# A change to a kernel

A Trainium2 kernel in Tile. Each change is traced through the code before it is run; then its result is given, and at the end why.

## The inputs

From the reference program:

~~~python
D_MODEL = 1024
BATCH = 1
SEQ = 2048
DEPTH = 1
CTX_LEN = 256
GRID_W = 64
CHUNK = 128
ROWS_PER_CHUNK = CHUNK // GRID_W
GM_HEADS = 8
GM_HEAD_DIM = 128
GM_WIDTH = GM_HEADS * GM_HEAD_DIM
SSD_HEADS = 16
SSD_HEAD_DIM = 64
SSD_WIDTH = SSD_HEADS * SSD_HEAD_DIM
SSD_STATE = 128
SSD_GROUPS = 2
SSD_HPG = SSD_HEADS // SSD_GROUPS
SSD_CONV = 5
SSD_CHUNK = 128
CONV_CH = SSD_WIDTH + 2 * SSD_GROUPS * SSD_STATE
SSD_IN_WIDTH = SSD_WIDTH + CONV_CH + 2 * SSD_HEADS
MIX_WIDTH = GM_WIDTH + SSD_WIDTH
IN_WIDTH = 2 * GM_WIDTH + SSD_IN_WIDTH
FFN_HIDDEN = -(-8 * D_MODEL // (3 * 256)) * 256
N_MOD = 6
EPS = 1e-6
kernel_name = "hybrid_gmlp_ssd_dit_block"
_first_inputs = setup_inputs
_narrow_inputs = setup_inputs
~~~

The reference program's inputs, by name, type and shape:

~~~text
x: float32 [1, 2048, 1024]
c: float32 [1, 1024]
ctx: float32 [1, 256, 1024]
c_ctx: float32 [1024]
w_ada: float32 [1, 1024, 6144]
b_ada: float32 [1, 6144]
norm1_w: float32 [1, 1024]
w_in: float32 [1, 1024, 4640]
gm_norm_w: float32 [1, 1024]
gm_ws: float32 [1, 8, 128, 128]
gm_bs: float32 [1, 8, 128]
conv_w: float32 [1, 5, 1536]
conv_b: float32 [1, 1536]
ssd_A_log: float32 [1, 2, 16]
ssd_dt_bias: float32 [1, 2, 16]
ssd_D: float32 [1, 16]
ssd_norm_w: float32 [1, 1024]
w_out: float32 [1, 2048, 1024]
norm2_w: float32 [1, 1024]
ffn_w13: float32 [1, 1024, 5632]
ffn_w2: float32 [1, 2816, 1024]
final_norm_w: float32 [1024]
~~~

## The kernel

This version passes the check below. Parts that the changes do not touch are left out, as marked.

~~~python
from contextlib import ExitStack
import concourse.bass as bass
import concourse.tile as tile
from concourse import bass_utils, mybir
from concourse._compat import with_exitstack
F32 = mybir.dt.float32
F32R = mybir.dt.float32r
I32 = mybir.dt.int32
AF = mybir.ActivationFunctionType
ALU = mybir.AluOpType
PSUM = bass.MemoryType.PSUM
P = 128
D = 1024
KT = D // P
SEQ = 2048
CTX = 256
NCH = SEQ // P
NCC = CTX // P
TB = 512
# ... lines 20 to 36 stand in the diff
HID = 2816
NJ = HID // P
EPS = 1e-6
GELU_C = 0.7978845608028654
GELU_A = 0.044715
U_XBC = 0
# ... lines 43 to 46 left out
U_F = U_O + 16
# ... lines 48 to 61 left out
C_ID = 512
C_N = 640
R_X = 0
R_B = 512
R_C = 640
R_WF = 768
# ... lines 68 to 74 stand in the diff
    keep = ctx.enter_context(tc.tile_pool(name="keep", bufs=1))
# ... lines 76 to 82 stand in the diff
    pss = ctx.enter_context(tc.tile_pool(name="pss", bufs=4, space=PSUM))
# ... lines 84 to 93 stand in the diff
        return sp.tile([P, 64], F32, name="sml", tag="sml")
    def mmp():
        return psm.tile([P, TB], F32, name="mmp", tag="mmp")
    def smp():
# ... lines 98 to 105 stand in the diff
    fscr = [tc.dram_tile([1, 4 * 32 * P], F32, name=f"fscr{i}") for i in range(4)]
    hscr = [tc.dram_tile([P, D], F32, name=f"hscr{i}") for i in range(NCH)]
    zscr = [tc.dram_tile([P, D], F32, name=f"zscr{i}") for i in range(NCH)]
    mscr = [tc.dram_tile([P, SEQ], F32, name=f"mscr{i}") for i in range(8)]
    gmscr = [tc.dram_tile([P, SEQ], F32, name=f"gmscr{i}") for i in range(8)]
    sscr = [tc.dram_tile([D, TB], F32, name=f"sscr{i}") for i in range(4)]
    rscr = [tc.dram_tile([1, TB], F32, name=f"rscr{i}") for i in range(4)]
    r2scr = [tc.dram_tile([1, TB], F32, name=f"r2scr{i}") for i in range(4)]
    x2scr = [tc.dram_tile([P, SEQ], F32, name=f"x2scr{i}") for i in range(8)]
    vec = keep.tile([P, V_N], F32, name="vec")
    DMA.dma_start(vec, vecs)
    cc_sb = keep.tile([P, KT, 2], F32, name="cc_sb")
    DMA.dma_start(cc_sb, cc)
    ident = keep.tile([P, P], F32, name="ident")
    DMA.dma_start(ident, csts[:, C_ID:C_ID + P])
    ones = keep.tile([P, P], F32, name="ones")
    V.memset(ones, 1.0)
    eps_t = keep.tile([P, 1], F32, name="eps_t")
    V.memset(eps_t, EPS)
    m_sb = keep.tile([P, 48, 2], F32, name="m_sb")
    a1 = keep.tile([P, KT, 2], F32, name="a1")
    a2 = keep.tile([P, KT], F32, name="a2")
    sc_t = keep.tile([P, KT, 2], F32, name="sc_t")
    S.activation(sc_t, cc_sb, AF.Tanh, scale=0.5)
    V.scalar_tensor_tensor(out=sc_t, in0=sc_t, scalar=1.0, in1=cc_sb, op0=ALU.add, op1=ALU.mult)
# ... lines 131 to 144 left out
        V.tensor_tensor(out=m_sb[:, 0:16, :], in0=pt[:, :32].rearrange("p (a b) -> p a b", b=2),
                        in1=bc(vec[:, V_BADA:V_BADA + 16].rearrange("p (a o) -> p a o", o=1), 2), op=ALU.add)
# ... lines 147 to 163 left out
        V.tensor_tensor(out=m_sb[:, 16:48, 0], in0=mr[:, :, 0], in1=mr[:, :, 1], op=ALU.add)
        V.tensor_tensor(out=m_sb[:, 16:48, 0], in0=m_sb[:, 16:48, 0], in1=vec[:, V_BADA + 16:V_BADA + 48], op=ALU.add)
        V.scalar_tensor_tensor(out=a2, in0=m_sb[:, 32:40, 0], scalar=1.0, in1=vec[:, V_N2:V_N2 + 8], op0=ALU.add, op1=ALU.mult)
# ... lines 167 to 171 left out
    for _ in range(2):
        for j0 in range(0, NJ, JG):
# ... lines 174 to 187 left out
    def load_unit(u):
        eng = G if u >= U_F else V
        st = ws.tile([P, D], F32, name="ws", tag="ws")
        DMA.dma_start(st, wall[u])
        hi = wp.tile([P, D], F32R, name="whi", tag="whi")
        lo = wp.tile([P, D], F32R, name="wlo", tag="wlo")
        S.copy(hi, st)
        eng.tensor_tensor(out=lo, in0=st, in1=hi.bitcast(F32), op=ALU.subtract)
# ... lines 196 to 202 left out
    def newton(ms, w):
# ... lines 204 to 206 left out
        V.tensor_scalar(out=yi, in0=ms.bitcast(I32), scalar1=1, scalar2=None, op0=ALU.arith_shift_right)
        V.tensor_scalar(out=yi, in0=yi, scalar1=-1, scalar2=0x5F3759DF, op0=ALU.mult, op1=ALU.add)
        for _ in range(3):
            V.tensor_tensor(out=a, in0=y, in1=y, op=ALU.mult)
            V.scalar_tensor_tensor(out=a, in0=a, scalar=-0.5, in1=ms, op0=ALU.mult, op1=ALU.mult)
            V.scalar_tensor_tensor(out=y, in0=a, scalar=1.5, in1=y, op0=ALU.add, op1=ALU.mult)
        return y
    def rstd_of(ps, n, mk):
        rb, t = mk(), mk()
        S.activation(rb[:, :n], ps[:, :n], AF.Ln, scale=1.0 / D, bias=eps_t)
        S.activation(rb[:, :n], rb[:, :n], AF.Exp, scale=-0.5)
        V.scalar_tensor_tensor(out=t[:, :n], in0=rb[:, :n], scalar=-0.5 / D, in1=rb[:, :n], op0=ALU.mult, op1=ALU.mult)
        V.scalar_tensor_tensor(out=t[:, :n], in0=ps[:, :n], scalar=EPS * D, in1=t[:, :n], op0=ALU.add, op1=ALU.mult)
        V.scalar_tensor_tensor(out=rb[:, :n], in0=t[:, :n], scalar=1.5, in1=rb[:, :n], op0=ALU.add, op1=ALU.mult)
        return rb
    def rstd_bcast(xs, n, mk):
        ps = smp()
        for k in range(KT):
            sq = mk()
            S.activation(sq[:, :n], xs[k][:, :n], AF.Square)
            PE.matmul(ps[:, :n], lhsT=ones, rhs=sq[:, :n], start=(k == 0), stop=(k == KT - 1))
        return rstd_of(ps, n, mk)
    def sq_acc(acc, x, mk):
        sq = mk()
        S.activation(sq[:, :TB], x, AF.Square)
        if acc is None:
            return sq
        G.tensor_tensor(out=acc[:, :TB], in0=acc[:, :TB], in1=sq[:, :TB], op=ALU.add)
# ... lines 235 to 242 stand in the diff
        acc = None
        for k in range(KT):
            t = mk()
            DMA.dma_start(t[:, :TB], xT[k * P:(k + 1) * P, tb * TB:(tb + 1) * TB])
            acc = sq_acc(acc, t[:, :TB], mk)
            yield
        rstd_store(acc, rscr[tb], mk)
        yield
    def load_rb(src, mk):
# ... lines 252 to 263 stand in the diff
            t = xin()
            DMA.dma_start(t[:, :TB], xT[k * P:(k + 1) * P, tb * TB:(tb + 1) * TB])
            h = actt()
# ... lines 267 to 285 stand in the diff
        in1=bc(vec[:, V_N1:V_N1 + 8].rearrange("p (a o) -> p a o", o=1), 2), op0=ALU.add, op1=ALU.mult)
    cw = cst.tile([P, 12, 6], F32, name="cw")
    V.tensor_scalar(out=cw[:, :, 0:5], in0=vec[:, V_CW:V_CW + 60].rearrange("p (a b) -> p a b", b=5),
                    scalar1=0.5, scalar2=None, op0=ALU.mult)
    V.tensor_scalar(out=cw[:, :, 5], in0=vec[:, V_CB:V_CB + 12], scalar1=0.5, scalar2=None, op0=ALU.mult)
    masks = cst.tile([P, C_ID], F32, name="masks")
    DMA.dma_start(masks, csts[:, 0:C_ID])
    row = cst.tile([P, 80], F32, name="row")
    DMA.dma_start(row, rows.broadcast_to([P, 80]))
    WDN = (KT - 1) * 32 + P
    wd_hi = cst.tile([P, WDN], F32R, name="wd_hi")
    wd_lo = cst.tile([P, WDN], F32R, name="wd_lo")
    wd = ws.tile([P, D], F32, name="ws", tag="ws")[:, :WDN]
    G.memset(wd[:, KT * 32:], 0.0)
    DMA.dma_start(wd[:, :KT * 32], wdt)
    S.copy(wd_hi, wd)
    V.tensor_tensor(out=wd_lo, in0=wd, in1=wd_hi.bitcast(F32), op=ALU.subtract)
    negA = cst.tile([P, 32], F32, name="negA")
    S.activation(negA, row[:, 32:64], AF.Exp)
    V.tensor_scalar(out=negA, in0=negA, scalar1=-1.0, scalar2=None, op0=ALU.mult)
    NT = NCH + NCC
# ... lines 307 to 310 left out
    ddt = cst.tile([P, NT, 32], F32, name="ddt")
    tot = cst.tile([P, NT, 32], F32, name="tot")
    halo = cst.tile([P, 12, 2], F32, name="halo")
    def dt_block(c0, stat):
        nch = sum(n for n, _ in stat) // P
        ps = smp()
        i = 0
        for n, xs in stat:
# ... lines 319 to 329 left out
        V.tensor_tensor(out=v3(r), in0=v3(ps), in1=row[:, 0:32].rearrange("p (o b) -> p o b", o=1).broadcast_to([P, nch, 32]), op=ALU.add)
# ... lines 331 to 334 left out
        V.scalar_tensor_tensor(out=dt, in0=v3(r), scalar=0.0, in1=v3(e), op0=ALU.max, op1=ALU.add)
        a = r
        V.tensor_tensor(out=v3(a), in0=dt, in1=negA.rearrange("p (o b) -> p o b", o=1).broadcast_to([P, nch, 32]), op=ALU.mult)
# ... lines 338 to 343 left out
        cs = slice(c0, c0 + nch)
        V.tensor_copy(acs[:, cs, :], v3(pi))
        V.tensor_scalar(out=nacs[:, cs, :], in0=acs[:, cs, 16:32], scalar1=-1.0, scalar2=None, op0=ALU.mult)
        for q in range(2):
            pq = smp()
            c4 = c0 + q * 4
            PE.transpose(out=pq[:, :P], in_=acs[:, c4:c4 + 4, :].rearrange("p a b -> p (a b)"), identity=ident)
            t = tma()
            S.copy(t[:, :P], pq[:, :P])
            DMA.dma_start(fscr[c4 // 4].rearrange("o (r x) -> (o r) x", x=P), t[:, :P])
        S.activation(eac[:, cs, :], v3(pi), AF.Exp)
        S.activation(ddt[:, cs, :], v3(px), AF.Exp)
        V.tensor_tensor(out=ddt[:, cs, :], in0=ddt[:, cs, :], in1=dt, op=ALU.mult)
        S.activation(tot[:, cs, :], v3(pt), AF.Exp)
    def conv(raw, ch, n):
        acc = tma()
        S.activation(acc[:, :n], raw[:, 0:n], AF.Identity, scale=cw[:, ch, 0:1], bias=cw[:, ch, 5:6])
        for j in range(1, 5):
            V.scalar_tensor_tensor(out=acc[:, :n], in0=raw[:, j:j + n], scalar=cw[:, ch, j:j + 1], in1=acc[:, :n],
                                   op0=ALU.mult, op1=ALU.add)
        th = tma()
        S.activation(th[:, :n], acc[:, :n], AF.Tanh)
        V.scalar_tensor_tensor(out=acc[:, :n], in0=th[:, :n], scalar=1.0, in1=acc[:, :n], op0=ALU.add, op1=ALU.mult)
        return acc
    def to_tok(o, n, q, ch):
# ... lines 369 to 377 stand in the diff
                      t[:, :n].rearrange("p (c x) -> p c x", x=P))
# ... lines 379 to 390 stand in the diff
                if ch < 10:
                    to_tok(o, TB, q, ch)
                if ch in (8, 9):
                    bt[j] = o
                if ch >= 10:
                    g = ch - 10
# ... lines 397 to 406 stand in the diff
                                        in1=masks[:, m:m + P].rearrange("p (o x) -> p o x", o=1).broadcast_to([P, 4, P]), op=ALU.mult)
# ... lines 408 to 414 stand in the diff
            rc = None
            if hc is not None:
                psc = mmp()
                cs = slice(256, 258) if ch >= 10 else slice(0, 258)
                mm3(psc[:, cs], [(hi[:, k * P:(k + 1) * P], lo[:, k * P:(k + 1) * P], hc[k][:, 0, cs], hc[k][:, 1, cs]) for k in range(KT)])
                S.copy(raws[0][:, 0:2], psc[:, 256:258])
                if ch < 10:
                    rc = tmp()
                    S.copy(rc[:, 2:258], psc[:, 0:256])
                    G.memset(rc[:, 0:2], 0.0)
                    G.memset(rc[:, 258:260], 0.0)
            else:
                G.memset(raws[0][:, 0:2], 0.0)
            for j in range(2):
                ps = mmp()
                mm3(ps, [(hi[:, k * P:(k + 1) * P], lo[:, k * P:(k + 1) * P], hs[j][k][:, 0, :], hs[j][k][:, 1, :]) for k in range(KT)])
                S.copy(raws[j][:, 2:514], ps)
                if j == 0:
                    G.tensor_copy(raws[1][:, 0:2], raws[0][:, 512:514])
                    if blk == 1:
                        G.tensor_copy(halo[:, ch, :], raws[0][:, 2:4])
                else:
                    G.tensor_copy(raws[0][:, 514:516], raws[1][:, 2:4])
                    if blk == 1:
                        G.memset(raws[1][:, 514:516], 0.0)
# ... lines 440 to 449 stand in the diff
        V.scalar_tensor_tensor(out=s[:, :TB], in0=s[:, :TB], scalar=1.0, in1=ps, op0=ALU.add, op1=ALU.mult)
        S.activation(s[:, :TB], s[:, :TB], AF.Tanh, scale=GELU_C)
        V.scalar_tensor_tensor(out=s[:, :TB], in0=s[:, :TB], scalar=1.0, in1=ps, op0=ALU.add, op1=ALU.mult)
        return s
    def stat_terms(hs, c, us, off):
        j, cc_ = divmod(c, 4)
        cs = slice(cc_ * P, (cc_ + 1) * P)
        r = []
        for k in range(KT):
            hi, lo = us[k // 2]
            fs = slice((k % 2) * TB, (k % 2 + 1) * TB)
            r.append((hs[j][k][:, 0, cs], hs[j][k][:, 1, cs], hi[:, fs], lo[:, fs]))
        return r
    def proj_u(blk, hs):
        for h0 in range(0, 8, 2):
            us = [unit(U_U + h0), unit(U_U + h0 + 1)]
            for j in range(2):
                ts_ = slice((blk * 2 + j) * TB, (blk * 2 + j + 1) * TB)
                for i, (hi, lo) in enumerate(us):
                    m = tmp()
                    DMA.dma_start(m[:, :TB], mscr[h0 + i][:, ts_])
                    ps = mmp()
                    mm3(ps, [(hi[:, k * P:(k + 1) * P], lo[:, k * P:(k + 1) * P], hs[j][k][:, 0, :], hs[j][k][:, 1, :]) for k in range(KT)])
# ... lines 473 to 476 left out
    def proj_v(blk, hs):
        def mixing(hh, j, vh):
            ts_ = slice((blk * 2 + j) * TB, (blk * 2 + j + 1) * TB)
            for h in range(4):
                hd = hh * 4 + h
                gw = sp.tile([P, 2, P], F32, name="gw", tag="gw", bufs=2)
                DMA.dma_start(gw[:, 0, :], gmw[:, hd * P:(hd + 1) * P])
                DMA.dma_start(gw[:, 1, :], gmb[:, hd * P:(hd + 1) * P].broadcast_to([P, P]))
                ps = smp()
                for c in range(4):
                    PE.matmul(ps[:, c * P:(c + 1) * P], lhsT=vh[c][:, h * P:(h + 1) * P], rhs=gw[:, 0, :], start=True, stop=True)
                m = tmp()
                V.scalar_tensor_tensor(out=m[:, :TB].rearrange("p (c x) -> p c x", x=P), in0=ps.rearrange("p (c x) -> p c x", x=P),
                                       scalar=vec[:, V_GN + hd:V_GN + hd + 1], in1=gw[:, 1:2, :].broadcast_to([P, 4, P]),
                                       op0=ALU.mult, op1=ALU.add)
                DMA.dma_start(mscr[hd][:, ts_], m[:, :TB])
        prev = None
        for hh in range(2):
            us = [unit(U_V + hh * 4 + i) for i in range(4)]
            for j in range(2):
                vh = []
                for c in range(4):
                    ps = mmp()
                    mm3(ps, stat_terms(hs, j * 4 + c, us, 0))
                    v = gelu2(ps, xin)
                    sq = tmp()
                    ms = sml()[:, :4]
                    for h in range(4):
                        S.activation(sq[:, h * P:(h + 1) * P], v[:, h * P:(h + 1) * P], AF.Square, accum_out=ms[:, h:h + 1])
                    V.tensor_scalar(out=ms, in0=ms, scalar1=1.0 / P, scalar2=4 * EPS, op0=ALU.mult, op1=ALU.add)
                    r = newton(ms, 4)
                    G.tensor_tensor(out=v[:, :TB].rearrange("p (a b) -> p a b", b=P), in0=v[:, :TB].rearrange("p (a b) -> p a b", b=P),
                                    in1=bc(r.rearrange("p (a o) -> p a o", o=1), P), op=ALU.mult)
                    vh.append(v)
                    if c == 1 and prev is not None:
# ... lines 512 to 519 stand in the diff
            us = [unit(U_Z + g * 4 + i) for i in range(4)]
            for c in range(8):
                ps = mmp()
                mm3(ps, stat_terms(hs, c, us, 0))
                t = tmp()
                S.activation(t[:, :TB], ps, AF.Tanh, scale=0.5)
                V.scalar_tensor_tensor(out=t[:, :TB], in0=t[:, :TB], scalar=1.0, in1=ps, op0=ALU.add, op1=ALU.mult)
                DMA.dma_start(zscr[blk * 8 + c][:, g * TB:(g + 1) * TB], t[:, :TB])
                yield
    def state_in(rc, g, ci, d):
        xd = tma()
        o = d * 16 + g * 8
        G.tensor_tensor(out=xd[:, :TB].rearrange("p (a b) -> p a b", b=HD),
# ... lines 533 to 540 stand in the diff
        if h is None:
            hn = pool.tile([P, TB], F32, name=f"h{d}{g}", tag=f"h{d}{g}")
            V.tensor_copy(hn, ps)
            return hn
        o = d * 16 + g * 8
        t = tma()
        G.tensor_tensor(out=t[:, :TB].rearrange("p (a b) -> p a b", b=HD), in0=h.rearrange("p (a b) -> p a b", b=HD),
                        in1=bc(tot[:, ci, o:o + 8].rearrange("p (a o) -> p a o", o=1), HD), op=ALU.mult)
        V.tensor_tensor(out=h, in0=t[:, :TB], in1=ps, op=ALU.add)
        return h
    hst = {}
    def load_rec(pool, ci, g, full):
        rc = pool.tile([P, R_N], F32, name="rec_sb", tag="rec_sb")
        w = R_N if full else R_C
        DMA.dma_start(rc[:, :w], rec[ci // 4][g][ci % 4][:, :w])
        return rc
    def ssd_ctx(rp, hp):
        for g in range(2):
            c0, c1 = load_rec(rp, 16, g, False), load_rec(rp, 17, g, False)
            for d, order in ((0, ((16, c0), (17, c1))), (1, ((17, c1), (16, c0)))):
                h = None
                for ci, rc in order:
                    h = state_step(hp, rc, g, ci, d, h)
                hst[(d, g)] = h
                yield
    def ssd_bwd(rp, hp, chunks):
        for c in chunks:
            for g in range(2):
                DMA.dma_start(hscr[c][:, g * TB:(g + 1) * TB], hst[(1, g)])
                if c > 0:
# ... lines 571 to 579 stand in the diff
            fb, bb = tma()[:, :TB], tma()[:, :TB]
            o = ((c % 4) * 32 + h0) * P
            DMA.dma_start(fb, fscr[c // 4][:, o:o + TB].broadcast_to([P, TB]))
            DMA.dma_start(bb, fscr[c // 4][:, o + 16 * P:o + 16 * P + TB].broadcast_to([P, TB]))
            A = tma()[:, :TB]
            for e in range(4):
                es = slice(e * P, (e + 1) * P)
                h = h0 + e
                S.activation(bb[:, es], bb[:, es], AF.Identity, bias=nacs[:, c, h:h + 1])
                V.scalar_tensor_tensor(out=fb[:, es], in0=fb[:, es], scalar=acs[:, c, h:h + 1], in1=bb[:, es], op0=ALU.subtract, op1=ALU.min)
                S.activation(A[:, es], rc[:, R_WF:R_WF + P], AF.Copy, scale=dt_sb[:, c, h:h + 1])
                V.scalar_tensor_tensor(out=A[:, es], in0=rc[:, R_WB:R_WB + P], scalar=dt_sb[:, c, 16 + h:17 + h], in1=A[:, es], op0=ALU.mult, op1=ALU.add)
            S.activation(fb, fb, AF.Exp)
# ... lines 593 to 657 stand in the diff
            t = xin()
            if half == 0:
                DMA.dma_start(t[:, :TB], gmscr[k][:, tb * TB:(tb + 1) * TB])
                sn = 0.5
            else:
                DMA.dma_start(t[:, :TB], sscr[tb][k * P:(k + 1) * P, :])
                sn = vec[:, V_SN + k:V_SN + k + 1]
            a = actt()
            S.activation(a[:, 0, :], t[:, :TB], AF.Copy, scale=sn)
            V.scalar_tensor_tensor(out=a[:, 1, :], in0=t[:, :TB], scalar=sn, in1=a[:, 0, :].bitcast(F32), op0=ALU.mult, op1=ALU.subtract)
            hj.append(a)
        return hj
    def out_half(blk, half, hs):
        acc = [None, None]
        for m0 in range(0, 8, 2):
            us = [unit(U_O + half * 8 + m0), unit(U_O + half * 8 + m0 + 1)]
            for j in range(2):
                ts_ = slice((blk * 2 + j) * TB, (blk * 2 + j + 1) * TB)
                for i, (hi, lo) in enumerate(us):
                    m = m0 + i
                    ps = mmp()
                    mm3(ps, [(hi[:, k * P:(k + 1) * P], lo[:, k * P:(k + 1) * P], hs[j][k][:, 0, :], hs[j][k][:, 1, :]) for k in range(KT)])
                    t = tmp()
# ... lines 681 to 688 left out
    def early(gen, total, lead, fn, box):
        for i in range(total):
            if i == total - lead:
                box.extend(fn())
            if next(gen, 0) is StopIteration:
                break
            yield
        yield from gen
    def run(*gens):
# ... lines 698 to 700 left out
        while len(done) < len(live):
            for i, l in enumerate(live):
                if i in done:
                    continue
                l[2] += l[1] if main[0] is not None else 1
                while l[2] >= 1:
                    l[2] -= 1
                    try:
                        next(l[0])
                    except StopIteration:
                        done.add(i)
                        break
    def chain(*gens):
        for g in gens:
            yield from g
# ... lines 716 to 739 stand in the diff
    run((chain(proj_v(1, hs), proj_u(1, hs), early(proj_z(1, hs), 16, LEAD, lambda: [load_h1(j, load_rb(rscr[j], tmp)) for j in range(2)], h0)), 1),
        (chain(ssd_ctx(rp, hp), ssd_bwd(rp, hp, range(15, 7, -1)), stats_x(0, tma), stats_x(1, tma), ada_rest(tma)), 1.4))
    hs = h0
    for _ in xbc(0, hs, None):
        pass
    dt_block(0, stat(hs))
    m1, m0, s0, s1, h2 = [], [], [], [], []
    run((chain(proj_z(0, hs), proj_v(0, hs), early(proj_u(0, hs), 16, 6, lambda: [load_mix(2, 0), load_mix(3, 0)], m1),
# ... lines 748 to 754 stand in the diff
        for k in range(KT):
            t = xin()
            DMA.dma_start(t[:, :TB], x2scr[k][:, tb * TB:(tb + 1) * TB])
            h = actt()
            modulate(t, rb, h, 0, TB, a2[:, k:k + 1], m_sb[:, 24 + k, 0:1])
            hj.append(h)
        return hj
# ... lines 762 to 767 stand in the diff
        acts = []
        for jj in range(j0, j0 + n):
            ug = unit(U_F + 3 * jj)
            uu = unit(U_F + 3 * jj + 1)
            for j in range(2):
                pg, pu = mmp(), mmp()
                for ps, (hi, lo) in ((pg, ug), (pu, uu)):
                    mm3(ps, [(hi[:, k * P:(k + 1) * P], lo[:, k * P:(k + 1) * P], hs[j][k][:, 0, :], hs[j][k][:, 1, :]) for k in range(KT)])
                t = tmp()[:, :TB]
                S.activation(t, pg, AF.Silu)
                V.tensor_tensor(out=t, in0=t, in1=pu, op=ALU.mult)
                a = a2p.tile([P, 2, TB], F32R, name="act2", tag="act2")
                S.copy(a[:, 0, :], t)
                V.tensor_tensor(out=a[:, 1, :], in0=t, in1=a[:, 0, :].bitcast(F32), op=ALU.subtract)
                acts.append(a)
        return acts
    def ffn2(j0, n, acts, x2, by_tb=False):
        us = [unit(U_F + 3 * (j0 + i) + 2) for i in range(n)]
        for m, j in ([(m, j) for j in range(2) for m in range(8)] if by_tb else [(m, j) for m in range(8) for j in range(2)]):
            ms_ = slice(m * P, (m + 1) * P)
            ps = smp()
            mm3(ps, [(us[i][0][:, ms_], us[i][1][:, ms_], acts[2 * i + j][:, 0, :], acts[2 * i + j][:, 1, :]) for i in range(n)])
# ... lines 790 to 824 stand in the diff
                for _ in ffn2(*prev, x2):
# ... lines 826 to 832 stand in the diff
    def col(a):
        return np.ascontiguousarray(a.reshape(-1, P).T)
    def stat_units(w):
        k, n = w.shape
        return w.reshape(KT, P, n // P, P).transpose(2, 1, 0, 3).reshape(n // P, P, KT * P)
    def move_units(w):
        return w.reshape(4, 2, P, 2, TB).transpose(3, 0, 2, 1, 4).reshape(8, P, 2 * TB)
# ... lines 840 to 843 left out
    f = np.empty((NJ, 3, P, D), w2.dtype)
    f[:, 0] = stat_units(w13[:, :HID])
    f[:, 1] = stat_units(w13[:, HID:])
    f[:, 2] = w2.reshape(NJ, P, D)
    wall = np.concatenate([
        stat_units(w_in[:, 3072:4608]), stat_units(w_in[:, 0:1024]), move_units(w_in[:, 1024:2048]),
        move_units(w_in[:, 2048:3072]), stat_units(wo[:D]), stat_units(wo[D:]), f.reshape(3 * NJ, P, D)])
    vecs = np.concatenate([
        col(g["b_ada"][0]), col(g["norm1_w"][0]), col(g["norm2_w"][0]), col(g["final_norm_w"]), col(g["ssd_norm_w"][0]),
        col(g["gm_norm_w"][0]), col(g["conv_b"][0]),
        g["conv_w"][0].reshape(5, 12, P).transpose(2, 1, 0).reshape(P, 60)], axis=1)
    rows = np.concatenate([g["ssd_dt_bias"][0].reshape(-1), g["ssd_A_log"][0].reshape(-1), g["ssd_D"][0]])[None]
    i = np.arange(P)
    cs = np.zeros((P, C_N), np.float32)
    cs[:, C_LE:C_LE + P] = i[:, None] <= i[None]
    cs[:, C_GT:C_GT + P] = i[:, None] > i[None]
    cs[:, C_GE:C_GE + P] = i[:, None] >= i[None]
# ... lines 861 to 867 stand in the diff
        "wad2": g["w_ada"][0][:, 2048:].T.reshape(32, P, D), "vecs": vecs, "rows": rows, "gmb": g["gm_bs"][0].reshape(1, -1), "wall": wall,
        "wdt": w_in[:, 4608:].reshape(KT, P, 32).transpose(1, 0, 2).reshape(P, KT * 32),
        "gmw": g["gm_ws"][0].transpose(2, 0, 1).reshape(P, D), "csts": cs,
    }
    return {k: np.ascontiguousarray(v) for k, v in out.items()}
def kernel(**inputs):
    import numpy as _np
    import concourse.bacc as _bacc
    from concourse.bass_utils import run_bass_kernel_spmd as _run
# ... lines 877 to 879 left out
    for name, a in lay.items():
        arrays[f"in_{name}_dram"] = a
        args.append(nc.dram_tensor(f"in_{name}_dram", a.shape, mybir.dt.from_np(a.dtype), kind="ExternalInput").ap())
    args.append(nc.dram_tensor("out_0_dram", (D, SEQ), F32, kind="ExternalOutput").ap())
    with tile.TileContext(nc) as tc:
        kernel_body(tc, *args)
    r = _run(nc, [arrays], core_ids=[0])
    return _np.ascontiguousarray(r.results[0]["out_0_dram"].T)[None]
~~~

## The check

Each version is built for the chip and then run in the instruction-level simulator with its race detector on. The run must end, and the outputs must be finite and agree with the reference within bounds. A version can fail by a data race, a semaphore race, a deadlock, NaN or inf, wrong values, a read of memory that it has not written, or a refusal by the build. The simulator fills memory that was never written with NaN and refuses most reads of bytes that still belong to an earlier tile. Tile gives a tile its slot at its first write; tiles of one tag take their slots in the order in which the code first writes them, while other ready work may be reordered; a deadlock over slots is found when the kernel is built. The race detector takes semaphore waits and drains, with what follows from them, as order. Queue order serves between TensorE's matmuls and transposes, except in the row-tile case below; on another engine it does not order a compute instruction's write after an earlier compute instruction's read, whatever the distance. It also counts as data races, when nothing orders them, two engines on one PSUM bank and 32-partition quadrant, reads included; two matmuls from different row tiles of one tiling mode into one bank and quadrant; and two Pool instructions in which different Q7 cores both read or both write the same 16 partitions, the cores being counted from each operand's start partition. A wait on an engine's compute instruction covers its earlier compute instructions. Most reads of SBUF or PSUM bytes last written under another tensor's name are refused, padding included.

## Change 1, to the kernel above

~~~diff
--- before.py
+++ after.py
@@ -20,17 +20,13 @@
 BLK = 1024
 NH = 16
 HD = 64
-NTMP = 6
-NTMA = 9
+NTMF = 6
+NTMA = 13
+NREC = 3
 NX = 8
 PRE = 3
 NWP = 6
-SIDE = 2.35
-L_T = 30
-L_G = 30
-L_S = 30
-L_V = 30
-L_X = 30
+SIDE = 2.85
 NA2 = 5
 JG = 2
 XBC_ORDER = (8, 10, 9, 11, 0, 1, 2, 3, 4, 5, 6, 7)
@@ -68,7 +64,7 @@
 R_WB = 896
 R_N = 1024
 @with_exitstack
-def kernel_body(ctx: ExitStack, tc: tile.TileContext, xT, ctxT, cc, crow, wad1, wad2, vecs, rows,
+def kernel_body(ctx: ExitStack, tc: tile.TileContext, xT, ctxp, cc, crow, wad1, wad2, vecs, rows,
                              gmb, wall, wdt, gmw, csts, outT, dbg=None):
     nc = tc.nc
     V, S, G, PE, DMA = nc.vector, nc.scalar, nc.gpsimd, nc.tensor, nc.sync
@@ -76,7 +72,6 @@
     wp = ctx.enter_context(tc.tile_pool(name="wp", bufs=NWP))
     ws = ctx.enter_context(tc.tile_pool(name="ws", bufs=2))
     ap_ = ctx.enter_context(tc.tile_pool(name="act", bufs=16))
-    tp = ctx.enter_context(tc.tile_pool(name="tmp", bufs=NTMP))
     xi = ctx.enter_context(tc.tile_pool(name="xin", bufs=NX))
     sp = ctx.enter_context(tc.tile_pool(name="sml", bufs=8))
     psm = ctx.enter_context(tc.tile_pool(name="psm", bufs=4, space=PSUM))
@@ -84,10 +79,9 @@
     mix = ctx.enter_context(ExitStack())
     cst = mix.enter_context(tc.tile_pool(name="cst", bufs=1))
     tpa = mix.enter_context(tc.tile_pool(name="tmpa", bufs=NTMA))
-    def tmp(nm="t"):
-        return tp.tile([P, 520], F32, name="tmp", tag="tmp")
-    def tma(nm="t"):
+    def tma():
         return tpa.tile([P, 520], F32, name="tma", tag="tma")
+    tmp = tma
     def xin():
         return xi.tile([P, 520], F32, name="xin", tag="xin")
     def sml():
@@ -98,8 +92,6 @@
         return pss.tile([P, TB], F32, name="smp", tag="smp")
     def actt():
         return ap_.tile([P, 2, TB], F32R, name="actt", tag="actt")
-    def late(n):
-        return tc.high_priority(offset=-n)
     def bc(ap, n):
         return ap.broadcast_to(list(ap.shape[:-1]) + [n])
     rec = [[tc.dram_tile([4 if i < 4 else 2, P, R_N], F32, name=f"rec{i}{g}") for g in range(2)] for i in range(5)]
@@ -235,8 +227,7 @@
         return acc
     def rstd_store(acc, dst, mk):
         ps = smp()
-        with late(L_S):
-            PE.matmul(ps, lhsT=ones, rhs=acc[:, :TB], start=True, stop=True)
+        PE.matmul(ps, lhsT=ones, rhs=acc[:, :TB], start=True, stop=True)
         rb = rstd_of(ps, TB, mk)
         DMA.dma_start(dst, rb[0:1, :TB])
     def stats_x(tb, mk):
@@ -252,12 +243,12 @@
         rb = mk()
         DMA.dma_start(rb[:, :TB], src.broadcast_to([P, TB]))
         return rb
-    def modulate(xt, rb, dst, col, n, a, sh):
+    def modulate(xt, rb, dst, col, n, a, sh, eng=None):
         s = slice(col, col + n)
-        V.scalar_tensor_tensor(out=xt[:, s], in0=xt[:, s], scalar=a, in1=rb[:, s], op0=ALU.mult, op1=ALU.mult)
-        S.activation(dst[:, 0, s], xt[:, s], AF.Identity, bias=sh)
-        V.scalar_tensor_tensor(out=dst[:, 1, s], in0=xt[:, s], scalar=sh, in1=dst[:, 0, s].bitcast(F32),
-                               op0=ALU.add, op1=ALU.subtract)
+        G.tensor_tensor(out=xt[:, s], in0=xt[:, s], in1=rb[:, s], op=ALU.mult)
+        S.activation(xt[:, s], xt[:, s], AF.Identity, scale=a, bias=sh)
+        S.copy(dst[:, 0, s], xt[:, s])
+        (eng or V).tensor_tensor(out=dst[:, 1, s], in0=xt[:, s], in1=dst[:, 0, s].bitcast(F32), op=ALU.subtract)
     def load_h1(tb, rb):
         hs = []
         for k in range(KT):
@@ -267,19 +258,34 @@
             modulate(t, rb, h, 0, TB, a1[:, k, 0:1], m_sb[:, k, 0:1])
             hs.append(h)
         return hs
-    xc = []
-    for k in range(KT):
-        t = tma()
-        DMA.dma_start(t[:, :CTX], ctxT[k * P:(k + 1) * P, :])
-        DMA.dma_start(t[:, CTX:CTX + 2], xT[k * P:(k + 1) * P, BLK - 2:BLK])
-        xc.append(t)
-    rbc = rstd_bcast(xc, 258, tmp)
-    x2b = []
+    def sum_sq(xs, n):
+        acc = None
+        for x in xs:
+            sq = tma()
+            S.activation(sq[:, :n], x, AF.Square)
+            if acc is not None:
+                V.tensor_tensor(out=acc[:, :n], in0=acc[:, :n], in1=sq[:, :n], op=ALU.add)
+            else:
+                acc = sq
+        ps = smp()
+        PE.matmul(ps[:, :n], lhsT=ones, rhs=acc[:, :n], start=True, stop=True)
+        return rstd_of(ps, n, tma)
+    NX2 = CTX + 2
+    xcs = []
+    for i in range(KT // 2):
+        t = wp.tile([P, D], F32R, name="wlo", tag="wlo").bitcast(F32)
+        DMA.dma_start(t[:, :2 * NX2], ctxp[i])
+        xcs += [t[:, 0:NX2], t[:, NX2:2 * NX2]]
+    x2s = []
     for k in range(KT):
         t = xin()
         DMA.dma_start(t[:, :TB], xT[k * P:(k + 1) * P, 2 * TB:3 * TB])
-        x2b.append(t)
-    rb2 = rstd_bcast(x2b, TB, tmp)
+        x2s.append(t[:, :TB])
+    rb2 = sum_sq(x2s, TB)
+    rbc = sum_sq(xcs, NX2)
+    for xs, rb, n in ((x2s, rb2, TB), (xcs, rbc, NX2)):
+        for x in xs:
+            V.tensor_tensor(out=x, in0=x, in1=rb[:, :n], op=ALU.mult)
     ada_first()
     V.scalar_tensor_tensor(
         out=a1, in0=m_sb[:, 8:16, :], scalar=1.0,
@@ -369,9 +375,8 @@
         g, coff = (ch // 4, R_X + (ch % 4) * P) if ch < 8 else (ch - 8, R_B)
         nt = n // P
         ps = smp()
-        with late(L_X):
-            for c in range(nt):
-                PE.transpose(out=ps[:, c * P:(c + 1) * P], in_=o[:, c * P:(c + 1) * P], identity=ident)
+        for c in range(nt):
+            PE.transpose(out=ps[:, c * P:(c + 1) * P], in_=o[:, c * P:(c + 1) * P], identity=ident)
         t = tma()
         S.copy(t[:, :n], ps[:, :n])
         DMA.dma_start(rec[q][g][:, :, coff:coff + P].rearrange("c p x -> p c x"),
@@ -379,12 +384,12 @@
     def xbc(blk, hs, hc):
         tb0 = blk * 2
         bt = {}
-        def finish(ch, raws, rc):
-            if rc is not None:
-                o = conv(rc, ch, 256)
-                to_tok(o, 256, 4, ch)
+        def convs(ch, raws, rc):
+            return (conv(rc, ch, 256) if rc is not None else None), [conv(raws[j], ch, TB) for j in range(2)]
+        def finish(ch, oc, os):
+            if oc is not None:
+                to_tok(oc, 256, 4, ch)
                 yield
-            os = [conv(raws[j], ch, TB) for j in range(2)]
             for j in range(2):
                 o = os[j]
                 q = tb0 + j
@@ -397,10 +402,9 @@
                     DMA.dma_start(rec[q][g][:, :, R_C:R_C + P].rearrange("c p x -> p c x"),
                                   o[:, :TB].rearrange("p (c x) -> p c x", x=P))
                     ps = smp()
-                    with late(L_X):
-                        for c in range(4):
-                            cs = slice(c * P, (c + 1) * P)
-                            PE.matmul(ps[:, cs], lhsT=bt[j][:, cs], rhs=o[:, cs], start=True, stop=True)
+                    for c in range(4):
+                        cs = slice(c * P, (c + 1) * P)
+                        PE.matmul(ps[:, cs], lhsT=bt[j][:, cs], rhs=o[:, cs], start=True, stop=True)
                     for roff, m in ((R_WF, C_LE), (R_WB, C_GE)):
                         t = tma()
                         V.tensor_tensor(out=t[:, :TB].rearrange("p (c x) -> p c x", x=P), in0=ps.rearrange("p (c x) -> p c x", x=P),
@@ -408,7 +412,7 @@
                         DMA.dma_start(rec[q][g][:, :, roff:roff + P].rearrange("c p x -> p c x"),
                                       t[:, :TB].rearrange("p (c x) -> p c x", x=P))
                 yield
-        prev = None
+        s1 = s2 = None
         for ch in XBC_ORDER:
             hi, lo = unit(U_XBC + ch)
             raws = [xin() for _ in range(2)]
@@ -440,10 +444,14 @@
                     else:
                         G.tensor_copy(raws[1][:, 514:516], halo[:, ch, :])
                 yield
-            if prev is not None:
-                yield from finish(*prev)
-            prev = (ch, raws, rc)
-        yield from finish(*prev)
+            if s2 is not None:
+                yield from finish(*s2)
+                s2 = None
+            if s1 is not None:
+                s2 = (s1[0],) + convs(*s1)
+            s1 = (ch, raws, rc)
+        yield from finish(*s2)
+        yield from finish(s1[0], *convs(*s1))
     def gelu2(ps, mk):
         s = mk()
         S.activation(s[:, :TB], ps, AF.Square, scale=GELU_A ** 0.5)
@@ -512,8 +520,7 @@
                         mixing(*prev)
                     yield
                 prev = (hh, j, vh)
-        with late(L_V):
-            mixing(*prev)
+        mixing(*prev)
         yield
     def proj_z(blk, hs):
         for g in range(2):
@@ -533,8 +540,7 @@
                         in0=rc[:, R_X:R_X + TB].rearrange("p (a b) -> p a b", b=HD),
                         in1=bc(ddt[:, ci, o:o + 8].rearrange("p (a o) -> p a o", o=1), HD), op=ALU.mult)
         ps = smp()
-        with late(L_G):
-            PE.matmul(ps, lhsT=rc[:, R_B:R_B + P], rhs=xd[:, :TB], start=True, stop=True)
+        PE.matmul(ps, lhsT=rc[:, R_B:R_B + P], rhs=xd[:, :TB], start=True, stop=True)
         return ps
     def state_step(pool, rc, g, ci, d, h):
         ps = state_in(rc, g, ci, d)
@@ -571,9 +577,12 @@
                     rc = load_rec(rp, c, g, False)
                     hst[(1, g)] = state_step(hp, rc, g, c, 1, hst[(1, g)])
                 yield
-    def ssd_g(rp, c, g):
-        rc = load_rec(rp, c, g, True)
-        b3 = lambda t: t.rearrange("p (a b) -> p a b", b=P)
+    h3 = lambda t: t.rearrange("p (a b) -> p a b", b=HD)
+    hv = lambda ap: bc(ap.rearrange("p (a o) -> p a o", o=1), HD)
+    def y_load(rp, c, g):
+        return {"rc": load_rec(rp, c, g, True)}
+    def y_seg(st, c, g):
+        rc = st["rc"]
         Gt = []
         for q in range(2):
             h0 = g * 8 + q * 4
@@ -593,65 +602,86 @@
             G.tensor_tensor(out=A, in0=A, in1=fb, op=ALU.mult)
             Gt.append(A)
             yield
-        return rc, Gt
-    def ssd_yg(hp, c, g, rc, Gt, ms):
-        gs = slice(g * TB, (g + 1) * TB)
-        h3 = lambda t: t.rearrange("p (a b) -> p a b", b=HD)
-        hv = lambda ap: bc(ap.rearrange("p (a o) -> p a o", o=1), HD)
+        st["G"] = Gt
+        if c < NCH - 1:
+            xd = tma()[:, :TB]
+            G.tensor_tensor(out=h3(xd), in0=h3(rc[:, R_X:R_X + TB]), in1=hv(ddt[:, c, g * 8:g * 8 + 8]), op=ALU.mult)
+            st["xd"] = xd
         hb = tma()[:, :TB]
-        DMA.dma_start(hb, hscr[c][:, gs])
+        DMA.dma_start(hb, hscr[c][:, g * TB:(g + 1) * TB])
+        st["hb"] = hb
+        yield
+    def y_out(st, c, g, ms):
+        rc, Gt, hb = st["rc"], st["G"], st["hb"]
+        h = hst[(0, g)]
         py, pf, pb = smp(), smp(), smp()
-        with late(L_G):
-            PE.matmul(pf, lhsT=rc[:, R_C:R_C + P], rhs=hst[(0, g)], start=True, stop=True)
-            PE.matmul(pb, lhsT=rc[:, R_C:R_C + P], rhs=hb, start=True, stop=True)
+        PE.matmul(pf, lhsT=rc[:, R_C:R_C + P], rhs=h, start=True, stop=True)
+        PE.matmul(pb, lhsT=rc[:, R_C:R_C + P], rhs=hb, start=True, stop=True)
+        for e in range(8):
+            PE.matmul(py[:, e * HD:(e + 1) * HD], lhsT=Gt[e // 4][:, (e % 4) * P:(e % 4 + 1) * P],
+                      rhs=rc[:, R_X + e * HD:R_X + (e + 1) * HD], start=True, stop=True)
         ya, yb = tma()[:, :TB], hb
         V.tensor_tensor(out=h3(ya), in0=h3(pf), in1=hv(eac[:, c, g * 8:g * 8 + 8]), op=ALU.mult)
         V.tensor_tensor(out=h3(yb), in0=h3(pb), in1=hv(eac[:, c, 16 + g * 8:16 + g * 8 + 8]), op=ALU.mult)
         yield
-        for e in range(8):
-          with late(L_G):
-            PE.matmul(py[:, e * HD:(e + 1) * HD], lhsT=Gt[e // 4][:, (e % 4) * P:(e % 4 + 1) * P],
-                      rhs=rc[:, R_X + e * HD:R_X + (e + 1) * HD], start=True, stop=True)
         if c < NCH - 1:
-            hst[(0, g)] = state_step(hp, rc, g, c, 0, hst[(0, g)])
+            pS = smp()
+            PE.matmul(pS, lhsT=rc[:, R_B:R_B + P], rhs=st["xd"], start=True, stop=True)
+            G.tensor_tensor(out=h3(h), in0=h3(h), in1=hv(tot[:, c, g * 8:g * 8 + 8]), op=ALU.mult)
+            V.tensor_tensor(out=h, in0=h, in1=pS, op=ALU.add)
+        G.tensor_tensor(out=ya, in0=ya, in1=yb, op=ALU.add)
+        V.tensor_tensor(out=ya, in0=ya, in1=py, op=ALU.add)
+        G.tensor_tensor(out=h3(yb), in0=h3(rc[:, R_X:R_X + TB]), in1=hv(row[:, 64 + g * 8:64 + g * 8 + 8]), op=ALU.mult)
+        G.tensor_tensor(out=ya, in0=ya, in1=yb, op=ALU.add)
         yield
-        G.tensor_tensor(out=ya, in0=ya, in1=yb, op=ALU.add)
-        G.tensor_tensor(out=h3(yb), in0=h3(rc[:, R_X:R_X + TB]), in1=hv(row[:, 64 + g * 8:64 + g * 8 + 8]), op=ALU.mult)
-        V.tensor_tensor(out=ya, in0=ya, in1=py, op=ALU.add)
-        G.tensor_tensor(out=ya, in0=ya, in1=yb, op=ALU.add)
         zt = tma()[:, :TB]
-        DMA.dma_start(zt, zscr[c][:, gs])
+        DMA.dma_start(zt, zscr[c][:, g * TB:(g + 1) * TB])
         G.tensor_tensor(out=ya, in0=ya, in1=zt, op=ALU.mult)
         S.activation(zt, ya, AF.Square, accum_out=ms[:, g:g + 1])
         yield
         return ya
-    def ssd_fin(c, ys, ms):
+    def y_norm(ys, ms):
         V.tensor_scalar(out=ms, in0=ms, scalar1=1.0 / TB, scalar2=4 * EPS, op0=ALU.mult, op1=ALU.add)
         r = newton(ms, 2)
         for g in range(2):
             S.activation(ys[g], ys[g], AF.Copy, scale=r[:, g:g + 1])
+        yield
+    def y_store(ys, c):
+        for g in range(2):
             ps = smp()
             for i in range(4):
-              with late(L_T):
                 PE.transpose(out=ps[:, i * P:(i + 1) * P], in_=ys[g][:, i * P:(i + 1) * P], identity=ident)
             t = tma()[:, :TB]
             S.copy(t, ps)
             DMA.dma_start(sscr[c // 4][g * TB:(g + 1) * TB, (c % 4) * P:(c % 4 + 1) * P].rearrange("(i p) t -> p i t", p=P),
                           t.rearrange("p (i t) -> p i t", t=P))
             yield
-    def ssd_y(rp, hp, chunks):
-        nxt = yield from ssd_g(rp, chunks[0], 0)
-        for c in chunks:
-            ms = sml()[:, :2]
-            ys = []
-            for g in range(2):
-                rc, Gt = nxt
-                c2, g2 = (c, 1) if g == 0 else (c + 1, 0)
-                if c2 <= chunks[-1]:
-                    nxt = yield from ssd_g(rp, c2, g2)
-                y = yield from ssd_yg(hp, c, g, rc, Gt, ms)
-                ys.append(y)
-            yield from ssd_fin(c, ys, ms)
+    def ssd_y(rp):
+        its = [(c, g) for c in range(NCH) for g in range(2)]
+        st = {}
+        st[0] = y_load(rp, *its[0])
+        yield from y_seg(st[0], *its[0])
+        st[1] = y_load(rp, *its[1])
+        ys, ms, norm, store = [], None, None, None
+        for i, (c, g) in enumerate(its):
+            if i + 1 < len(its):
+                yield from y_seg(st[i + 1], *its[i + 1])
+            if norm is not None:
+                yield from y_norm(*norm[:2])
+                norm, store = None, (norm[0], norm[2])
+            if g == 0:
+                ys, ms = [], sml()[:, :2]
+            y = yield from y_out(st.pop(i), c, g, ms)
+            ys.append(y)
+            if i + 2 < len(its):
+                st[i + 2] = y_load(rp, *its[i + 2])
+            if store is not None and g == 0:
+                yield from y_store(*store)
+                store = None
+            if g == 1:
+                norm = (ys, ms, c)
+        yield from y_norm(*norm[:2])
+        yield from y_store(norm[0], norm[2])
     def load_mix(tb, half):
         hj = []
         for k in range(KT):
@@ -716,24 +746,37 @@
     cctx = ExitStack()
     cp = cctx.enter_context(tc.tile_pool(name="ctxp", bufs=1))
     hc = [cp.tile([P, 2, 258], F32R, name=f"hc{k}") for k in range(KT)]
-    for k in range(KT):
-        modulate(xc[k], rbc, hc[k], 0, 256, a1[:, k, 1:2], m_sb[:, k, 1:2])
-        modulate(xc[k], rbc, hc[k], 256, 2, a1[:, k, 0:1], m_sb[:, k, 0:1])
-    hs = [[]]
+    hs = [[], []]
+    def put(x, dst, n, a, sh):
+        G.tensor_scalar(out=x, in0=x, scalar1=a, scalar2=sh, op0=ALU.mult, op1=ALU.add)
+        S.copy(dst[:, 0, n], x)
+        V.tensor_tensor(out=dst[:, 1, n], in0=x, in1=dst[:, 0, n].bitcast(F32), op=ALU.subtract)
     for k in range(KT):
         h = actt()
-        modulate(x2b[k], rb2, h, 0, TB, a1[:, k, 0:1], m_sb[:, k, 0:1])
+        put(x2s[k], h, slice(0, TB), a1[:, k, 0:1], m_sb[:, k, 0:1])
         hs[0].append(h)
-    for _ in stats_x(3, tmp):
-        pass
-    hs.append(load_h1(3, load_rb(rscr[3], tmp)))
+    for k in range(KT):
+        put(xcs[k][:, 0:CTX], hc[k], slice(0, CTX), a1[:, k, 1:2], m_sb[:, k, 1:2])
+        put(xcs[k][:, CTX:NX2], hc[k], slice(CTX, NX2), a1[:, k, 0:1], m_sb[:, k, 0:1])
+    x3s = []
+    for k in range(0, KT, 2):
+        t = wp.tile([P, D], F32R, name="whi", tag="whi").bitcast(F32)
+        for i in range(2):
+            DMA.dma_start(t[:, i * TB:(i + 1) * TB], xT[(k + i) * P:(k + i + 1) * P, 3 * TB:4 * TB])
+            x3s.append(t[:, i * TB:(i + 1) * TB])
+    rb3 = sum_sq(x3s, TB)
+    for k in range(KT):
+        h = actt()
+        V.tensor_tensor(out=x3s[k], in0=x3s[k], in1=rb3[:, :TB], op=ALU.mult)
+        put(x3s[k], h, slice(0, TB), a1[:, k, 0:1], m_sb[:, k, 0:1])
+        hs[1].append(h)
     for _ in xbc(1, hs, hc):
         pass
     def stat(hs_):
         return [(TB, [(h[:, 0, :], h[:, 1, :]) for h in hj]) for hj in hs_]
     dt_block(8, stat(hs) + [(CTX, [(h[:, 0, 0:CTX], h[:, 1, 0:CTX]) for h in hc])])
     cctx.close()
-    rp = mix.enter_context(tc.tile_pool(name="recp", bufs=2))
+    rp = mix.enter_context(tc.tile_pool(name="recp", bufs=NREC))
     hp = mix.enter_context(tc.tile_pool(name="hp", bufs=1))
     LEAD = 8
     h0 = []
@@ -748,7 +791,7 @@
                early(out_half(1, 0, m1), 16, 4, lambda: [load_mix(0, 0), load_mix(1, 0)], m0),
                early(out_half(0, 0, m0), 16, 4, lambda: [load_mix(0, 1), load_mix(1, 1)], s0),
                early(out_half(0, 1, s0), 16, 2, lambda: [load_mix(2, 1), load_mix(3, 1)], s1)), 1),
-        (chain(ssd_bwd(rp, hp, range(7, -1, -1)), ssd_y(rp, hp, range(NCH))), SIDE))
+        (chain(ssd_bwd(rp, hp, range(7, -1, -1)), ssd_y(rp)), SIDE))
     def prep_h2(tb):
         rb = load_rb(r2scr[tb], tmp)
         hj = []
@@ -762,6 +805,9 @@
     for _ in early(out_half(1, 1, s1), 16, 4, lambda: [prep_h2(0), prep_h2(1)], h2):
         pass
     mix.close()
+    tpf = ctx.enter_context(tc.tile_pool(name="tmpf", bufs=NTMF, reuse_waits="tile"))
+    def tmp():
+        return tpf.tile([P, TB], F32, name="tmf", tag="tmf")
     xp = ctx.enter_context(tc.tile_pool(name="x2p", bufs=16, reuse_waits="tile"))
     a2p = ctx.enter_context(tc.tile_pool(name="act2", bufs=NA2, reuse_waits="tile"))
     def ffn1(j0, n, hs):
@@ -790,35 +836,43 @@
             V.scalar_tensor_tensor(out=x2[j][m], in0=ps, scalar=m_sb[:, 40 + m, 0:1], in1=x2[j][m], op0=ALU.mult, op1=ALU.add)
             if by_tb and m == 7:
                 yield
-    def final(blk, j, xj, on_pe):
+    def final(blk, j, xj):
         ts_ = slice((blk * 2 + j) * TB, (blk * 2 + j + 1) * TB)
-        if on_pe:
+        if blk == 1:
             rb = rstd_bcast(xj, TB, tmp)
         else:
             acc = None
             for k in range(KT):
                 acc = sq_acc(acc, xj[k], tmp)
+            yield
             ps = smp()
-            with late(L_S):
-                PE.matmul(ps, lhsT=ones, rhs=acc[:, :TB], start=True, stop=True)
+            PE.matmul(ps, lhsT=ones, rhs=acc[:, :TB], start=True, stop=True)
             rb = rstd_of(ps, TB, tmp)
         for k in range(KT):
             V.scalar_tensor_tensor(out=xj[k], in0=xj[k], scalar=vec[:, V_FN + k:V_FN + k + 1], in1=rb[:, :TB], op0=ALU.mult, op1=ALU.mult)
             DMA.dma_start(outT[k * P:(k + 1) * P, ts_], xj[k])
-    for blk in range(2):
-        hs = h2
-        x2 = []
+    def load_x2(blk):
+        r = []
         for j in range(2):
-            ts_ = slice((blk * 2 + j) * TB, (blk * 2 + j + 1) * TB)
             xj = []
             for k in range(KT):
                 t = xp.tile([P, TB], F32, name="x2", tag="x2")
-                DMA.dma_start(t, x2scr[k][:, ts_])
+                DMA.dma_start(t, x2scr[k][:, (blk * 2 + j) * TB:(blk * 2 + j + 1) * TB])
                 xj.append(t)
-            x2.append(xj)
+            r.append(xj)
+        return r
+    fins = []
+    for blk in range(2):
+        hs = h2
         prev = None
         for j0 in range(0, NJ, JG):
             acts = ffn1(j0, JG, hs)
+            for f in fins:
+                for _ in f:
+                    pass
+            fins = []
+            if j0 == 0:
+                x2 = load_x2(blk)
             if blk == 0 and j0 + JG >= NJ:
                 h2 = [prep_h2(2), prep_h2(3)]
             if prev is not None:
@@ -826,7 +880,9 @@
                     pass
             prev = (j0, JG, acts)
         for j, _ in enumerate(ffn2(*prev, x2, by_tb=True)):
-            final(blk, j, x2[j], blk == 1)
+            f = final(blk, j, x2[j])
+            next(f, None)
+            fins.append(f)
 def _layout(inputs):
     import numpy as np
     g = {k: np.asarray(v) for k, v in inputs.items()}
@@ -861,7 +917,8 @@
     cs[:, C_LT:C_LT + P] = i[:, None] < i[None]
     cs[:, C_ID:C_ID + P] = np.eye(P)
     out = {
-        "xT": g["x"][0].T, "ctxT": g["ctx"][0].T,
+        "xT": g["x"][0].T,
+        "ctxp": np.concatenate([g["ctx"][0].T, g["x"][0].T[:, BLK - 2:BLK]], axis=1).reshape(4, 2, P, CTX + 2).transpose(0, 2, 1, 3).reshape(4, P, 2 * (CTX + 2)),
         "cc": np.stack([g["c"][0].reshape(KT, P).T, g["c_ctx"].reshape(KT, P).T], axis=-1),
         "crow": g["c"],
         "wad1": g["w_ada"][0][:, :2048].reshape(4, 2, P, 4, TB).transpose(3, 0, 2, 1, 4).reshape(16, P, D),
~~~

### Trace

1. Hunks in order.
- Constants: NTMP 6 and NTMA 9 become NTMF 6 and NTMA 13; NREC=3; SIDE 2.35 to 2.85; the `L_*` offsets go.
- Signature: `ctxT` becomes `ctxp`. Pool `tmp` goes and `tmp = tma`. `late` goes everywhere.
- `modulate`: Pool multiply, ScalarE affine, ScalarE copy, VectorE subtract.
- Prologue: `sum_sq`; context in four `wlo` tiles, x block 2 in `xin`, block 3 in four `whi` tiles, `put` on Pool.
- `xbc`: three-stage pipeline `s1`/`s2`.
- SSD: `y_load`, `y_seg`, `y_out`, `y_norm`, `y_store`; recp bufs 3; state updated in place.
- FFN: pool `tmpf`, `final` as a generator, `load_x2` after the first `ffn1`.
- `_layout`: packed `ctxp`.

2. Space per partition. Mix phase: minus 15×2080, plus 13×2080, plus one 4096-byte record: -4160+4096 = -64. Context phase: recp is not yet open, so -4160. FFN phase: the old 6×2080 = 12480 is replaced by `tmpf` 6×2048 = 12288, so -192. No phase grows.

3. `ctxp`: concat gives [1024, 258]; reshape(4,2,P,258), transpose(0,2,1,3), reshape(4,P,516). Row block i holds k=2i in columns 0:258 and k=2i+1 in 258:516. `t[:, 0:NX2], t[:, NX2:2 * NX2]` matches. Columns 256:258 are x at 1022 and 1023, as before. The dictionary order still follows the signature.

4. Prologue arithmetic. `sum_sq` adds squares over eight k, then one ones-matmul; `rstd_of` is unchanged. x is multiplied by rb, then `put` gives x*a+sh, with column 1 of `a1`/`m_sb` for context and column 0 for the two halo columns. That equals the old modulate. `G.tensor_scalar` takes two [P,1] fp32 scalars and SBUF operands only, so Pool's lack of PSUM access is not touched. `xcs` and `x3s` are written by DMA before any read, each within its own tile: 516 and 1024 of 1024 columns.

5. Could the borrowed `wlo`/`whi` tiles starve the weights? NWP is 6 per tag and four are taken. All `put` calls stand before `for _ in xbc(1, hs, hc)`, the first visible `unit` call, and their results go to `hc` and 16 `actt` tiles, taking no new wp tile. Releases therefore need no weight slot. The bodies of `unit` and `ada_first` are left out; nothing printed has them load units sooner. `xin`: eight x2s tiles, freed by `put` before `raws`.

6. `xbc` tma numbering: rc8=0; convs(8) takes 1..6 with o8 at 3 and 5; rc9=7; finish(8) takes 8..10; convs(10) takes 11..14; finish(10) takes 15..18. Even with strict rotation over 13, tile 16 takes tile 3's slot after the j=0 matmul has read `bt[0]`, and 18 takes 5's after j=1. Tile 20 (th) takes rc9's slot after its convolution. `raws` lives two channels, four of eight xin. After the loop, `finish(*s2)` and then s1 cover channels 6 and 7. The order 8, 10, 9, 11 holds, so `bt` is right.

7. SSD algebra. xd uses `ddt[:, c, g*8:...]`, the d=0 offset of `state_in`. `pf` reads h before the Pool multiply by tot; then `h = h + pS`. This equals the old `state_step`. The write after PE's read is another engine, and Tile tracks it on the h tile. ya sums pf, pb, py and D*x, then z. Chunk 15 skips xd in both places (`c < NCH - 1`).

8. PSUM smp, 4 slots: first writes are pf, pb, py, then pS. At pS only py must survive, since pf and pb have already been read. At the yield at most py is held, leaving three for main. Each tile is a bank. No circle.

9. recp, 3 slots: at `y_load(i+2)` only i+1 is still needed, because `st.pop(i)` has been used up. sml: one `ms` crosses a chunk, with newton's transient tiles, out of 8.

10. tma, 13 slots, is the tight one. After y_seg(i+1) with g=0: 4 for st[i] (two A, xd, hb), 4 for st[i+1], 2 old ys = 10. `out_half` with half 1 may keep two accumulators (its inner lines are left out) plus t and sq: 14. Is that a deadlock? The slot wait is a cycle only if every release needs a later tma allocation. py's matmuls read the two A tiles of st[i] and need only smp slots, so both can go, and pS frees xd with the fourth smp slot. That leaves 12 or fewer.

11. The next point: the yield after ya/yb. st[i+1] 4, ys 2, xd, ya, yb, accumulators 2, t, sq = 13. pS frees xd, and ya+yb and the following in-place Pool and VectorE work need no new tile, so yb can go too. At zt: 4+2+ya+zt+2 = 10. At y_store, transposes release ys before t is needed. No hard cycle, though the margin is thin.

12. Generator rates: is DRAM scratch read before it is written in code order? Main makes 16+17+16+48 = 97 steps. Side: 16 from ssd_bwd, 32×6 = 192, 16×3 = 48, total 256; 256/2.85 = 89.8. s1 reads sscr[2] and sscr[3] at about step 95, after the end. s0 at about 77 has about 219 side calls against roughly 150 needed for chunk 7. With 2.35, step 95 would give 223, so the new SIDE is what covers the longer yield count.

13. zscr: main runs first each round. (0,g=0) is read in side call 25, round 9; written in main call 1. (0,g=1) is read in call 31, round 11; written in call 9. (1,g=1) is read in call 46, round 17; written in call 10. Later chunks have more room, and chunks 8 to 15 were written by proj_z(1). hscr and rec come from completed generators.

14. Norm and store: at g=1 `norm = (ys, ms, c)`; the next g=0 runs y_norm, then y_out, then y_store. `ys, ms = [], ...` rebinds, so the stored list is intact. The last chunk is normalised and stored after the loop.

15. FFN. `tmp` is rebound after mix.close; closures such as `ffn1` and `final` take the new pool. `final` for blk 0 stops at its yield with acc built, and both are finished after `ffn1` of blk 1, before `load_x2(1)` claims x2 slots. Blk 1 has no yield on its branch, so `next(f, None)` runs it to the end. In blk 0 `x2` is set at j0==0, before `prev` is non-None. tmf: two acc plus t, rb and t stay within 6. At the last j0, three t held behind act2 (5 slots) and two rb make 5; actt slots come from already emitted ffn1 matmuls.

16. modulate: scale and bias are [P,1] SBUF operands; the result is rounded into F32R and the low part subtracted, mathematically the same. `rb[:, s]` is written by the broadcast DMA over 512 columns. Removing `late` changes priorities only.

17. Weighing: no certain fault was found. The riskiest new access is the shared 13-slot tma ring with accumulators and two segments in flight; the py matmul reading `Gt[e // 4]` frees slots without a new tile. Unseen `unit`, `ada_first` and `out_half` lines leave some doubt about a slot deadlock. The forecast is that the version passes.

Verdict before the run: it passes the check (chance of passing: 82 in 100).

### Result

The version passed the check.

## Why change 1 passed

A near version produced NaN or inf:

~~~text
NonfiniteError: sscr3_152 has 49152 nan elements, 75%
~~~

From that version to this one:

~~~diff
--- before.py
+++ after.py
@@ -27,5 +27,5 @@
 PRE = 3
 NWP = 6
-SIDE = 2.35
+SIDE = 2.85
 NA2 = 5
 JG = 2
~~~

The weakest point is that two generators share DRAM scratch by code order only. `lambda: [load_mix(2, 1), load_mix(3, 1)]` reads `sscr[2]` and `sscr[3]`, which `y_store` writes from the side chain. A read issued before its write has no earlier producer to wait for.

The main chain has 16+17+16+48 = 97 steps. The load comes in call 96, after 95 side rounds. The new side chain needs 16 + 32×6 + 16 + 32 = 256 calls. The old one needed 208, so `SIDE = 2.35` with 223 calls was enough there.

With the new yields and 2.35, the second half of chunk 12 is stored in call 220, and chunk 13 is not complete until call 235. At 223 calls `sscr[3]` holds only chunk 12, one of its four column blocks. A [128, 512] read has 65536 elements, and three unwritten quarters are 49152, the message's "49152 nan elements, 75%". `sscr[2]` was complete at call 205, which fits the message naming only sscr3.

With `SIDE = 2.85`, 256 calls end in round 90, before the load. The rule comes from the code's pacing plus the checker's NaN fill. The out_half yields are in left-out lines, but `early(..., 16, ...)` and the message's exact fraction support the count of 16.

On a chip. No chip run of this version is shown, and a pass in the simulator leaves that open.

The trace in hindsight. The forecast was right. Step 12 decided it: 97 main steps, 256 side calls, 89.8 rounds at 2.85, and 223 calls at 2.35, which it called too few. The near run confirms this. Its "roughly 150 needed for chunk 7" recounts to 145. Step 12 did not work out which chunks 223 calls store; that count gives chunks 0 to 12, so only chunk 12 in `sscr[3]`, and so the 75%.

Step 17's ranking put the 13-slot `tma` ring first, whereas the near version's failure was the pacing in step 12. The pass settles the doubts left open there about slot deadlock through the unseen `unit`, `ada_first` and `out_half` lines. Steps 5, 10 and 12 rested partly on those lines.

To carry over. When a change adds yields to a generator interleaved at a fixed rate with a reader of its DRAM scratch, recount both chains' calls up to each read and check that the rate still puts every write first.
